# A change to a kernel

A Trainium2 kernel in raw Bass. Each change is traced through the code before it is run; then its result is given, and at the end why.

## The inputs

From the reference program:

~~~python
D_MODEL = 1024
BATCH = 1
SEQ = 256
DEPTH = 2
DEC_BATCH = 1
DEC_SEQ = 1024
PAST_LEN = 128
HEAD_DIM = 64
D_MIX = D_MODEL
D_DIL = 3 * D_MIX // 8
D_NA = D_MIX // 4
D_CONV = D_MIX - D_DIL - D_NA
N_DIL_HEADS = D_DIL // HEAD_DIM
N_NA_HEADS = D_NA // HEAD_DIM
D_IN = 3 * D_MIX
CONV_WIDTH = 3
DIL_BRANCHES = ((128, 1), (512, 4), (2048, 16))
DIL_BLOCK = 128
GRID_W = 64
NA_ROWS = 8
NA_COLS = 16
NA_COL_BLOCK = 16
NA_KEY_COLS = 32
ROPE_THETA = 10000.0
D_FF = -(-8 * D_MODEL // (3 * 256)) * 256
RMS_EPS = 1e-6
kernel_name = 'hybrid_bidir_conv_dilated_natten_encoder'
_drawn_inputs = setup_inputs
def setup_inputs(seed: int = 0) -> dict:
    key = jax.random.key(seed)
    ks = jax.random.split(key, 14)
    nrm = lambda k, shape, scale: jax.random.normal(k, shape, jnp.float32) * scale
    gain = lambda k: 1.0 + 0.05 * jax.random.normal(k, (DEPTH, D_MODEL), jnp.float32)
    return {
        'x_prompt': nrm(ks[0], (BATCH, SEQ, D_MODEL), 1.0),
        'x_sample': nrm(ks[1], (DEC_BATCH, DEC_SEQ, D_MODEL), 1.0),
        'g_pre_mix': gain(ks[2]),
        'w_in': nrm(ks[3], (DEPTH, D_MODEL, D_IN), D_MODEL ** -0.5),
        'conv_w': nrm(ks[4], (DEPTH, CONV_WIDTH, D_CONV), CONV_WIDTH ** -0.5),
        'rpb': nrm(ks[5], (DEPTH, N_NA_HEADS, 2 * NA_ROWS - 1, 2 * NA_COLS - 1), 0.2),
        'w_out': nrm(ks[6], (DEPTH, D_MIX, D_MODEL), D_MIX ** -0.5),
        'g_post_mix': gain(ks[7]),
        'g_pre_ffn': gain(ks[8]),
        'w_gate': nrm(ks[9], (DEPTH, D_MODEL, D_FF), D_MODEL ** -0.5),
        'w_up': nrm(ks[10], (DEPTH, D_MODEL, D_FF), D_MODEL ** -0.5),
        'w_down': nrm(ks[11], (DEPTH, D_FF, D_MODEL), D_FF ** -0.5),
        'g_post_ffn': gain(ks[12]),
    }
def setup_inputs(seed=0):
    import zlib
    import numpy as np
    out = dict(_drawn_inputs(seed))
    spreads = {}
    factors = {}
    for name, (base, spread) in spreads.items():
        noise = np.random.default_rng([zlib.crc32(name.encode()), seed]).standard_normal(out[name].shape)
        drawn = base * np.exp(spread * noise) if base else spread * noise
        out[name] = __import__('jax').numpy.asarray(drawn.astype(out[name].dtype))
    for name, factor in factors.items():
        out[name] = (out[name] * factor).astype(out[name].dtype)
    return out
~~~

## The kernel

This version passes the check below. Parts that the changes do not touch are left out, as marked.

~~~python
from contextlib import ExitStack
import numpy as np
import concourse.bass as bass
from concourse import mybir
F32 = mybir.dt.float32
F32R = mybir.dt.float32r
ALU = mybir.AluOpType
ACT = mybir.ActivationFunctionType
P = 128
DEPTH = 2
D = 1024
KT = D // P
S_SAMPLE, S_PROMPT = 1024, 256
T = S_SAMPLE + S_PROMPT
CHUNKS = ((0, 512), (512, 512), (1024, 256))
# ... lines 16 to 40 left out
N_DQ = sum(len(quads(u[3])) for u in DIL_UNITS)
N_NQ = sum(len(quads(u[3])) for u in NA_UNITS)
NU = len(DIL_UNITS)
LAST = 4
# ... lines 45 to 51 stand in the diff
                cw=1, cout=1, gated=2, convolved=2, **ATT),
    "na": dict(trip=1, unit=3, gained=3, group=9, tp=N_NQ, pth=N_NQ, ptl=N_NQ, cell=5, bias_in=4,
               **ATT),
    "out": dict(trip=7, unit=21, group=24, mload=6, mlast=3, mhi=24, mlo=24, **UPDATE),
    "ffn0": dict(cleared=1, unit=1, gained=1, group=3, gate=3, sig=3, sgr=3),
    "ffn": dict(trip=2, unit=6, gained=4, group=36, gate=6, sig=6, sgr=6, h=6, hh=6, hl=6),
    "ffn1": dict(unit=5, gained=3, group=33, gate=3, sig=3, sgr=3, h=6, hh=6, hl=6),
# ... lines 59 to 66 stand in the diff
EARLY = 3
ALL_STEPS = tuple(range(KT + 1))
def squares_out():
    order = []
    for c in range(NCH):
        for nb in range(KT):
            order.append(("y", c, nb))
            if c:
                order += [("x", c - 1, k) for k in STEPS[nb] if k < KT]
    return order + [("x", NCH - 1, k) for k in range(KT)]
def squares_upd():
# ... lines 78 to 81 left out
    return order + [(kind, c, k) for kind, c in (("y", 2), ("x", 1), ("x", 2)) for k in range(KT)]
class Squares:
    def __init__(self, order):
        self.sq = {e: n for n, e in enumerate(order)}
        added = [e for e in order if e[2]]
        self.add = {e: n for n, e in enumerate(added)}
    def last_add(self, kind, c):
        return self.add[kind, c, KT - 1] + 1
SQ_OUT, SQ_UPD = Squares(squares_out()), Squares(squares_upd())
# ... lines 91 to 97 stand in the diff
        self.names = {k for p in PER.values() for k in p} | set(SAME)
        for k in self.names:
            per = sum(PER[s].get(SAME.get(k, k), 0) * COUNT[s] for s in ORDER)
            self.base[k] = layer * per + FIRST.get(k, 0)
# ... lines 102 to 106 left out
    def after(self, section, times=1):
# ... lines 108 to 130 left out
def build(nc, x, w_in, w_out, w_gate, w_up, w_down, gains, conv_w, rpb, tables, small, mixed, out):
    with ExitStack() as ctx:
        at = [SCRATCH]
        def place(name, shape, dt=F32, offset=None):
            size = int(np.prod(shape[1:])) * 4
            if offset is None:
                offset, at[0] = at[0], at[0] + (size + 31) // 32 * 32
            return nc.alloc_sbuf_tensor_at(name, shape, dt, offset=offset)
# ... lines 139 to 141 left out
        RS = place("RS", [P, T])
        RAW = [place(f"RAW{s}", [P, KT, P]) for s in range(3)]
        WH, WL = [], []
# ... lines 145 to 148 left out
        EYE = place("EYE", [P, 2 * P + GRID_W])
        ident, ones, cmask = EYE[:, 0:P], EYE[:, P:2 * P], EYE[:, 2 * P:]
        GP = place("GP", [P, 2 * KT])
        GL = place("GL", [P, 3 * KT])
        EPSC = place("EPSC", [P, 1])
# ... lines 154 to 156 left out
        NM = STAT[:, 0:4]
# ... lines 158 to 163 left out
        KL = [place(f"KL{h}", [P, T], F32R) for h in range(2)]
# ... lines 165 to 169 left out
        YB = place("YB", [P, T])
# ... lines 171 to 178 left out
        PTL = [place("PTL0", [P, 2, 4, P], F32R, offset=w3 + 4096),
               place("PTL1", [P, 2, 4, P], F32R, offset=tab - 4096)]
        at[0] = base
        SQ = place("SQ", [P, 2, 512])
        SSY = place("SSY", [P, 512])
# ... lines 184 to 189 stand in the diff
        ML = place("ML", [P, KT, 512], F32R)
        YO = [place(f"YO{c}", [P, KT, 512]) for c in range(2)]
        assert at[0] <= 229247, at[0]
        at[0] = past_norms
        ACC = place("ACC", [P, KT, T])
        past_acc = at[0]
        HH = [place(f"HH{j}", [P, T], F32R) for j in range(2)]
        HL = [place(f"HL{j}", [P, T], F32R) for j in range(2)]
        SG = place("SG", [P, T])
        HT = place("HT", [P, 2, 512])
        assert at[0] <= 229247, at[0]
        ZO = place("ZO", [P, 2, D], offset=past_acc)
        XIN = place("XIN", [P, TILES, D], offset=past_norms)
        PS = ctx.enter_context(nc.psum_tensor("PS", [P, 8, 512], F32))
        def sem(name):
            return ctx.enter_context(nc.semaphore(name))
# ... lines 206 to 217 left out
        s_gained = sem("gained")
        s_hi = sem("hi")
        s_lo = sem("lo")
        s_group = sem("group")
        s_drained = sem("drained")
        s_xh = sem("xh")
        s_xl = sem("xl")
        s_sq = sem("sq")
# ... lines 226 to 231 stand in the diff
        s_cell = sem("cell")
        s_swap = sem("swap")
        s_stack_hi = sem("stack_hi")
        s_stack_lo = sem("stack_lo")
# ... lines 236 to 253 left out
        s_yout = sem("yout")
# ... lines 255 to 267 left out
        s_cout = sem("cout")
# ... lines 269 to 278 left out
        def _(sp):
# ... lines 280 to 282 left out
            def load(at, k, matrix, L, col, ring=0, apart=False):
                slot = (ring + k) % 3
                sp.wait_ge(s_lo, at["lo"] + (k - 2))
# ... lines 286 to 290 left out
            def load_down(at, k, L, row):
                slot = (1 + k) % 3
                sp.wait_ge(s_lo, at["lo"] + (k - 2))
# ... lines 294 to 296 left out
            with sp.Fori(0, DEPTH) as L:
                at = At(L)
                sp.wait_ge(s_gained, at["gained"])
# ... lines 300 to 303 left out
                sp.wait_ge(s_xl, at["xl"])
# ... lines 305 to 308 left out
                def dil_loads(b, j, following):
                    for k, part in enumerate((1, 2, 0)):
                        load(b, k, "in", L, j * P + (3 * D_DIL + 3 * D_NA + part * D_CONV))
                    sp.wait_ge(s_cell, b["cell"])
# ... lines 313 to 338 left out
                for c, (t0, n) in enumerate(CHUNKS):
                    if c == 0:
                        sp.wait_ge(s_scored, at["scored"])
                        sp.wait_ge(s_yout, 16 * (at["yout"] - 1))
                        sp.wait_ge(s_cout, 16 * at["cout"])
                    else:
                        sp.wait_ge(s_mlo, at["mlo"] + 8 * c)
                    for b0, b1, done in ((0, LAST, s_mload), (LAST + 1, KT, s_mload),
                                         (LAST, LAST + 1, s_mlast)):
                        if done is s_mlast:
                            sp.wait_ge(s_yout, 16 * at["yout"])
# ... lines 350 to 376 left out
        def _(pool):
# ... lines 378 to 393 left out
            def add_square(at, order, event, kind, c, i):
# ... lines 395 to 398 left out
                pool.wait_ge(s_sq, at["sq"] + (order.sq[kind, c, i] + 1))
                if i > 1:
                    pool.wait_ge(s_part, at["part"] + (order.add[kind, c, i - 1] + 1))
# ... lines 402 to 415 left out
            with pool.Fori(0, DEPTH) as L:
# ... lines 417 to 423 left out
                with pool.Fori(0, 3) as j:
# ... lines 425 to 432 left out
                    for k, (t0, n, o) in enumerate(CONV_PARTS):
                        pool.wait_ge(s_drained, b["drained"] + 15)
                        pool.wait_ge(s_cell, b["cell"] + 13)
                        nc.gpsimd.tensor_tensor(TC[:, o:o + n], TA[:, t0:t0 + n], TB[:, t0:t0 + n],
                                                ALU.mult).then_inc(s_gated, 1)
                    low(b, 4, 1)
                    low(b, 5, 2)
                    for t0, n, o in CONV_PARTS:
                        pool.wait_ge(s_drained, b["drained"] + 18)
                        pool.wait_ge(s_cell, b["cell"] + 16)
# ... lines 443 to 471 left out
                def scaled_gate(at, i, c):
                    t0, n = CHUNKS[c]
                    pool.wait_ge(s_sig, at["sig"] + (i + 1))
                    nc.gpsimd.tensor_tensor(SG[:, t0:t0 + n], SG[:, t0:t0 + n], RS[:, t0:t0 + n],
                                            ALU.mult).then_inc(s_sgr, 1)
# ... lines 477 to 502 left out
                for kind, c, i in SQ_UPD.sq:
                    if (kind, c, i) == ("y", 2, 0):
                        pool.wait_ge(s_joined, at["joined"] + KT)
# ... lines 506 to 511 left out
        def _(act):
            def high(at, k, slot_w, free, gained=None, ring=0):
# ... lines 514 to 516 left out
                else:
                    act.wait_ge(s_gained, at["gained"] + (gained + 1))
                act.wait_ge(s_group, at["group"] + free)
                nc.scalar.activation(WH[slot_w][:, :, :], RAW[slot][:, :, :], ACT.Copy) \
                    .then_inc(s_hi, 1)
            def square(at, order, event, src, kind, c, i):
                n = CHUNKS[c][1]
                if i == 0:
                    if (kind, c - 1) in event:
                        act.wait_ge(s_sumd, at["sumd"] + (event[kind, c - 1] + 1))
                    elif at is not START:
                        act.wait_ge(s_sumd, at["sumd"])
                    dst = SSUM[kind][:, 0:n]
                else:
                    k = order.add[kind, c, i]
                    if k >= 2:
                        act.wait_ge(s_part, at["part"] + (k - 1))
                    elif at is not START:
                        act.wait_ge(s_part, at["part"])
                    dst = SQ[:, k % 2, 0:n]
# ... lines 537 to 546 stand in the diff
                nc.scalar.activation(XH[:, i, t0:t0 + n], Y[:, i, t_y:t_y + n], ACT.Copy) \
                    .then_inc(s_xh, 1)
                square(at, order, EVENT, Y[:, i, t_y:t_y + n], "x", c, i)
            act.wait_ge(s_started, 1)
            for c, (t0, n) in enumerate(CHUNKS):
                for i in range(KT):
                    act.wait_ge(s_turned, 8 * c + i + 1)
# ... lines 554 to 560 stand in the diff
                nc.scalar.activation(QS[1][64:128, :], TA[64:128, 0:T], ACT.Copy) \
                    .then_inc(s_stack_hi, 1)
            def split_k(b, src_ready):
                src_ready()
                for h in range(2):
                    own = TB[64 * h:64 * h + 64, 0:T]
                    for half in (h, 1 - h):
                        nc.scalar.activation(KH[h][64 * half:64 * half + 64, :], own, ACT.Copy) \
                            .then_inc(s_stack_hi, 1)
            def swap_halves(b, src, group, cell):
                act.wait_ge(s_drained, b["drained"] + group)
                act.wait_ge(s_cell, b["cell"] + cell)
                for q in range(4):
                    o = q ^ 1
                    nc.scalar.activation(TC[32 * o:32 * o + 32, 0:T], src[32 * q:32 * q + 32, 0:T],
                                         ACT.Copy).then_inc(s_swap, 1)
            def split_v(b, parts):
                for g in parts:
# ... lines 579 to 581 left out
                    nc.scalar.activation(V[:, a:a + n, :, 0:HD], ps, ACT.Copy).then_inc(s_vh, 1)
            def attention(b, units, banks, beside):
                starts = quad_starts(units)
                def exp(u):
                    i, h, k0, nkt = units[u]
                    act.wait_ge(s_masked, b["masked"] + (u + 1))
                    nc.scalar.activation(PR[:, u % 2, 0:nkt * P], PR[:, u % 2, 0:nkt * P], ACT.Exp,
                                         scale=-1.0, bias=NM[:, u % 4:u % 4 + 1],
# ... lines 590 to 598 left out
                def y_block(i):
                    act.wait_ge(s_yt, b["yt"] + (i + 1))
                    if i == 0:
                        act.wait_ge(s_yout, 16 * b["yout"])
# ... lines 603 to 608 left out
                for u in range(NU + 2):
                    if u < NU:
                        for g, (a, n) in enumerate(quads(units[u][3])):
# ... lines 612 to 614 left out
                            nc.scalar.activation(
                                PTH[u % 2][:, g, 0:n, :].rearrange("p t q -> p (t q)"),
                                PS[:, 4 + g, 0:n * P], ACT.Copy).then_inc(s_pth, 1)
# ... lines 618 to 628 left out
            with act.Fori(0, DEPTH) as L:
# ... lines 630 to 633 left out
                with act.Fori(0, 3) as j:
                    b = at.body("dil", j)
                    swap_halves(b, TB, 3, 0)
                    split_k(b, lambda: act.wait_ge(s_cell, b["cell"] + 5))
                    high(b, 0, 0, 3, gained=0)
                    swap_halves(b, TA, 6, 5)
                    split_q(b, lambda: act.wait_ge(s_cell, b["cell"] + 10))
# ... lines 641 to 649 left out
                    act.dma_start(mixed[bass.ds(j + 5, 1), :, :].rearrange("b p n -> (b p) n"),
                                  TB[:, 0:T]).then_inc(s_cout, 16)
                at.step("dil", 3)
                with act.Fori(0, 2) as j:
                    b = at.body("na", j)
                    split_k(b, lambda: act.wait_ge(s_drained, b["drained"] + 3))
                    split_q(b, lambda: act.wait_ge(s_drained, b["drained"] + 6))
# ... lines 657 to 663 left out
                def unit_high(u):
                    if u < 24:
                        high(at, u - 3, u % 3, u - 2)
                    if u == 24:
                        high(ffn, 0, 0, -2, gained=0)
                def mixed_high(c):
                    t0, n = CHUNKS[c]
                    act.wait_ge(s_mload, 16 * (at["mload"] + 2 * (c + 1)))
                    act.wait_ge(s_group, at["group"] + 8 * c)
                    for i in MIXED_ORDER:
                        if i == LAST:
                            act.wait_ge(s_mlast, 16 * (at["mlast"] + (c + 1)))
                        nc.scalar.activation(MH[:, i, 0:n], MS[:, i, 0:n], ACT.Copy) \
                            .then_inc(s_mhi, 1)
                mixed_high(0)
                for c, (t0, n) in enumerate(CHUNKS):
                    for nb in range(KT):
                        act.wait_ge(s_drained, at["drained"] + (8 * c + nb + 1))
                        square(at, SQ_OUT, EVENT, YO[c % 2][:, nb, 0:n], "y", c, nb)
# ... lines 683 to 699 stand in the diff
                    act.wait_ge(s_gate, at["gate"] + (i + 1))
                    nc.scalar.activation(SG[:, t0:t0 + n], SG[:, t0:t0 + n], ACT.Silu) \
                        .then_inc(s_sig, 1)
                def hidden_high(at, i, t, c):
                    t0, n = CHUNKS[c]
                    act.wait_ge(s_h, at["h"] + (i + 1))
                    nc.scalar.activation(HH[t][:, t0:t0 + n], HT[:, i % 2, 0:n], ACT.Copy) \
# ... lines 707 to 727 left out
                high(at, 0, 1, -27, gained=0, ring=1)
                high(at, 1, 0, -24, gained=1, ring=1)
                for c in range(NCH):
                    hidden_high(at, c, 0, c)
                high(at, 2, 1, 3, gained=2, ring=1)
# ... lines 733 to 737 left out
                    hidden_high(at, 3 + c, 1, c)
                at.step("ffn1")
                for kind, c, i in SQ_UPD.sq:
# ... lines 741 to 751 stand in the diff
                at.step("upd")
            for i in range(TILES):
                act.wait_ge(s_zt, 2 * i + 2)
                if i >= 2:
                    act.wait_ge(zouts[i % 2], 16 * (i // 2))
                nc.scalar.activation(ZO[:, i % 2, 0:512], PS[:, (2 * i) % 4, :], ACT.Copy) \
                    .then_inc(s_zo, 1)
                nc.scalar.activation(ZO[:, i % 2, 512:1024], PS[:, (2 * i + 1) % 4, :], ACT.Copy) \
                    .then_inc(s_zo, 1)
        @block.vector
        def _(dve):
            def scale_out(b, g, dst, t0, n, bank, factor=None):
                dve.wait_ge(s_group, b["group"] + (g + 1))
# ... lines 765 to 770 left out
            def drain_unit(b, k, dst, factor=None):
# ... lines 772 to 774 left out
            def rope(b, X, block, factor):
                dve.wait_ge(s_tab, 16 * (b["tab"]))
                dve.wait_ge(s_swap, b["swap"] + 4 * (block + 1))
                dve.wait_ge(s_drained, b["drained"] + 3 * (block + 1))
# ... lines 779 to 783 left out
                dve.wait_ge(s_cell, b["cell"] + (5 * block + 4))
                nc.vector.tensor_tensor(X[:, 0:T], X[:, 0:T], TC[:, 0:T], ALU.add).then_inc(s_cell, 1)
# ... lines 786 to 807 left out
            def attention(b, units, banks, table, beside=None):
# ... lines 809 to 819 left out
                def normalise(u):
# ... lines 821 to 824 left out
                    nc.vector.scalar_tensor_tensor(YN[:, i % 2, h * HD:h * HD + HD],
                                                   PS[:, banks[u % 2], 0:HD],
                                                   RC[:, u % 4:u % 4 + 1], OT[:, u % 2, :],
                                                   ALU.mult, ALU.add).then_inc(s_y, 1)
# ... lines 829 to 831 left out
                for u in range(NU + 1):
                    if beside is not None:
                        beside(u)
                    if u < NU:
                        for g, (a, n) in enumerate(quads(units[u][3])):
                            dve.wait_ge(s_pth, b["pth"] + (starts[u] + g + 1))
                            high = PTH[u % 2][:, g, 0:n, :].rearrange("p t q -> p (t q)")
                            nc.vector.tensor_tensor(
                                PTL[u % 2][:, g, 0:n, :].rearrange("p t q -> p (t q)"),
                                PS[:, 4 + g, 0:n * P], high.bitcast(F32), ALU.subtract) \
# ... lines 842 to 844 left out
                    if u < NU:
                        dve.wait_ge(s_exped, b["exped"] + (u + 1))
                        nc.vector.reciprocal(RC[:, u % 4:u % 4 + 1], SM[:, u % 4:u % 4 + 1]) \
# ... lines 848 to 856 stand in the diff
                    dve.wait_ge(s_rstd, at["rstd"] + (EVENT["y", c] + 1))
                if k < KT:
                    z = Y[:, k, t_y:t_y + n]
                    nz = at["z"] + (16 * c + 2 * k)
                    nc.vector.scalar_tensor_tensor(z, z, GL[:, which * KT - KT + k:which * KT - KT + k + 1],
                                                   RT[:, 0:n], ALU.mult, ALU.mult).then_inc(s_z, 1)
                    dve.wait_ge(s_joined, at["joined"] + (8 * c + k + 1))
# ... lines 864 to 866 left out
                if k:
                    i = k - 1
                    dve.wait_ge(s_xh, at["xh"] + (8 * c + i + 1))
# ... lines 870 to 872 left out
            nc.vector.memset(EPSC[:, :], EPS).then_inc(s_started, 1)
# ... lines 874 to 878 left out
            for c, (t0, n) in enumerate(CHUNKS):
                for i in range(KT):
                    dve.wait_ge(s_sq, 8 * c + i + 1)
# ... lines 882 to 888 stand in the diff
            def na_table(i, h, nkt):
                if 2 <= i < 6:
                    return IB[:, h, :, :].rearrange("p r k -> p (r k)")
# ... lines 892 to 894 left out
            with dve.Fori(0, DEPTH) as L:
                at = At(L)
                at.step("layer0")
                with dve.Fori(0, 3) as j:
                    b = at.body("dil", j)
                    dve.wait_ge(s_rstd, b["rstd"])
                    dve.wait_ge(s_cout, 16 * b["cout"])
# ... lines 902 to 909 left out
                    def convolution(u):
# ... lines 911 to 920 left out
                        if u == 15:
                            dve.wait_ge(s_cw, 16 * (b["cw"] + 1))
                            dve.wait_ge(s_gated, b["gated"] + 2)
                            nc.vector.tensor_scalar(TA[:, 0:T + 1], TC[:, 1:T + 2], CW[:, 1:2],
                                                    None, ALU.mult).then_inc(s_cell, 1)
                        if u in (17, 19):
                            tap = {17: 0, 19: 2}[u]
                            dve.wait_ge(s_cell, b["cell"] + (14 if tap == 0 else 15))
                            nc.vector.scalar_tensor_tensor(TA[:, 0:T + 1], TC[:, tap:tap + T + 1],
                                                           CW[:, tap:tap + 1], TA[:, 0:T + 1],
                                                           ALU.mult, ALU.add).then_inc(s_cell, 1)
                    attention(b, DIL_UNITS, DIL_OUT, dil_table, convolution)
                at.step("dil", 3)
                with dve.Fori(0, 2) as j:
                    b = at.body("na", j)
                    dve.wait_ge(s_cout, 16 * b["cout"])
# ... lines 937 to 946 left out
                    dve.wait_ge(s_cell, b["cell"] + 1)
                    nc.vector.tensor_copy(IB[:, :, :, :], EB[:, :, 2:12, :]).then_inc(s_cell, 1)
                    dve.wait_ge(s_cell, b["cell"] + 2)
# ... lines 950 to 952 left out
                    dve.wait_ge(s_cell, b["cell"] + 5)
                    attention(b, NA_UNITS, NA_OUT, na_table)
                at.step("na", 2)
                for c, (t0, n) in enumerate(CHUNKS):
# ... lines 957 to 961 left out
                    for nb in range(KT):
                        dve.wait_ge(s_group, at["group"] + (8 * c + nb + 1))
                        if c == 2 and nb == 0:
                            dve.wait_ge(s_xl, at["xl"] + 8)
                        nc.vector.tensor_copy(YO[c % 2][:, nb, 0:n], PS[:, nb % 4, 0:n]) \
# ... lines 967 to 979 stand in the diff
                dve.wait_ge(s_sq, at["sq"] + 48)
                dve.wait_ge(s_rstd, at["rstd"] + 5)
                end_of_out = EVENT["x", 2]
                out_at = at.after("layer0", 0)
                at.step("out")
                def gate_out(at, g, i, c, bank, up_before):
                    t0, n = CHUNKS[c]
# ... lines 987 to 990 left out
                def hidden_out(at, g, i, t, c, bank, sgr):
                    t0, n = CHUNKS[c]
                    dve.wait_ge(s_group, at["group"] + (g + 1))
# ... lines 994 to 996 left out
                    nc.vector.tensor_tensor(HT[:, i % 2, 0:n], PS[:, bank, 0:n], SG[:, t0:t0 + n],
                                            ALU.mult).then_inc(s_h, 1)
# ... lines 999 to 1004 left out
                def down_out(at, g0, cleared, groups=range(3 * KT), turn=0):
                    for g in groups:
                        c, nb = divmod(g, KT)
                        t0, n = CHUNKS[c]
                        dve.wait_ge(s_group, at["group"] + (g0 + g + 1))
                        if g == 0:
                            dve.wait_ge(s_cleared, cleared)
                        nc.vector.tensor_tensor(ACC[:, nb, t0:t0 + n], ACC[:, nb, t0:t0 + n],
                                                PS[:, 5 + (g + turn) % 3, 0:n], ALU.add) \
# ... lines 1014 to 1020 stand in the diff
                at.step("ffn0")
                with dve.Fori(0, 10) as j:
                    b = at.body("ffn", j)
# ... lines 1024 to 1039 left out
                upd = at.after("ffn1")
                for k in range(KT):
                    down_out(at, 9, at["cleared"], (k,), 1)
                    nc.vector.tensor_tensor(X[:, k, 0:512], XL[:, k, 0:512].bitcast(F32),
# ... lines 1044 to 1062 stand in the diff
        @block.tensor
        def _(pe):
            def products(out, wh, wl, xh, xl, first, last):
                nc.tensor.matmul(out, wh, xh, start=first, stop=False)
                nc.tensor.matmul(out, wh, xl, start=False, stop=False)
                return nc.tensor.matmul(out, wl, xh, start=False, stop=last)
            def group(at, slot_w, g, bank, c, back=3):
                t0, n = CHUNKS[c]
                pe.wait_ge(s_drained, at["drained"] + (g - back + 1))
                for t in range(KT):
                    last = products(PS[:, bank, 0:n], WH[slot_w][:, t, :],
                                    WL[slot_w][:, t, :], XH[:, t, t0:t0 + n],
                                    XL[:, t, t0:t0 + n], t == 0, t == KT - 1)
                last.then_inc(s_group, 1)
            def project(at, k, slot_w, g, banks, x_from=None, back=3):
                pe.wait_ge(s_lo, at["lo"] + (k + 1))
                for c in range(NCH):
                    if x_from is not None:
                        pe.wait_ge(s_xl, x_from + 8 * (c + 1))
                    group(at, slot_w, g + c, banks[c], c, back)
            def sum_partitions(at, order, event, kind, c):
                n = CHUNKS[c][1]
# ... lines 1085 to 1093 stand in the diff
            for c, (t0, n) in enumerate(CHUNKS):
                for i in range(KT):
                    if 8 * c + i >= 4:
                        pe.wait_ge(s_xl, 8 * c + i - 3)
                    for j in range(n // P):
                        last = nc.tensor.transpose(PS[:, XBANKS[i % 4], j * P:(j + 1) * P],
# ... lines 1100 to 1105 stand in the diff
                        pe.wait_ge(s_vl, b["vl"] + 1)
                    for j in range(n):
                        t = a + j
                        last = nc.tensor.transpose(PS[:, bank, j * P:(j + 1) * P],
                                                   TA[:, t * P:(t + 1) * P], ident)
                    last.then_inc(s_vt, 1)
            def attention(b, units, banks, beside=None):
                starts = quad_starts(units)
                def scores(u):
# ... lines 1115 to 1118 left out
                    for a, n in quads(nkt):
# ... lines 1120 to 1122 left out
                        last = nc.tensor.matmul(bank, q, KL[h][:, keys], start=False, stop=True)
                    last.then_inc(s_scored, 1)
                def turn(u):
# ... lines 1126 to 1129 left out
                    for g, (a, n) in enumerate(quads(nkt)):
                        for j in range(n):
                            last = nc.tensor.transpose(
                                PS[:, 4 + g, j * P:(j + 1) * P],
                                PR[:, u % 2, (a + j) * P:(a + j + 1) * P], ident)
                        last.then_inc(s_tp, 1)
                def values(u):
# ... lines 1137 to 1143 left out
                    for g, (a, n) in enumerate(quads(nkt)):
                        pe.wait_ge(s_ptl, b["ptl"] + (starts[u] + g + 1))
                        for j in range(n):
                            v = V[:, k0 + a + j, h, :]
                            nc.tensor.matmul(o, PTH[u % 2][:, g, j, :], v, start=a + j == 0, stop=False)
                            last = nc.tensor.matmul(o, PTL[u % 2][:, g, j, :], v, start=False,
                                                    stop=a + j == nkt - 1)
                    last.then_inc(s_pv, 1)
                def turn_y(i):
                    pe.wait_ge(s_y, b["y"] + (2 * i + 2))
                    nc.tensor.transpose(PS[:, banks[1], 0:P], YN[:, i % 2, :], ident).then_inc(s_yt, 1)
                pe.wait_ge(s_stack_lo, b["stack_lo"] + 6)
                pe.wait_ge(s_drained, b["drained"] + 9)
# ... lines 1157 to 1175 left out
            with pe.Fori(0, DEPTH) as L:
                at = At(L)
                at.step("layer0")
                with pe.Fori(0, 3) as j:
# ... lines 1180 to 1182 left out
                    def convolution(u, part):
# ... lines 1184 to 1188 left out
                        if u % 2 == 0 and part == 0:
                            if c == 0:
                                pe.wait_ge(s_lo, b["lo"] + (1 + k))
                            pe.wait_ge(s_drained, b["drained"] + (9 + g))
                        for t in range(4 * (u % 2) + 2 * part, 4 * (u % 2) + 2 * part + 2):
                            last = products(PS[:, 7, 0:n], WH[k][:, t, :], WL[k][:, t, :],
                                            XH[:, t, t0:t0 + n], XL[:, t, t0:t0 + n], t == 0,
                                            t == KT - 1)
                        if u % 2 and part == 1:
                            last.then_inc(s_group, 1)
# ... lines 1199 to 1206 left out
                for c, (t0, n) in enumerate(CHUNKS):
                    for nb in range(KT):
                        u = 8 * c + nb
                        pe.wait_ge(s_lo, at["lo"] + (u - 3 + 1))
                        pe.wait_ge(s_drained, at["drained"] + (u - 3 + 1))
                        for k, t in enumerate(MIXED_ORDER):
                            if nb == 0:
                                pe.wait_ge(s_mlo, at["mlo"] + (8 * c + k + 1))
                            last = products(PS[:, nb % 4, 0:n], WH[u % 3][:, t, :],
# ... lines 1216 to 1233 stand in the diff
                    for g in groups:
                        c, nb = divmod(g, KT)
                        t0, n = CHUNKS[c]
                        if g == 0:
                            pe.wait_ge(s_lo, at["lo"] + (k + 2))
                        if nb == 0:
                            pe.wait_ge(s_hl, at["hl"] + (hl + c + 1))
                        pe.wait_ge(s_drained, at["drained"] + (g0 + g - 3 + 1))
                        for t in range(2):
                            last = products(PS[:, 5 + (g + turn) % 3, 0:n], WH[2 + t][:, nb, :],
                                            WL[2 + t][:, nb, :], HH[t][:, t0:t0 + n],
                                            HL[t][:, t0:t0 + n], t == 0, t == 1)
                        last.then_inc(s_group, 1)
# ... lines 1247 to 1254 left out
                project(at, 0, 1, 0, (3, 4, 5))
                project(at, 1, 0, 3, (0, 1, 2))
                project(at, 2, 1, 6, (3, 4, 5))
# ... lines 1258 to 1268 stand in the diff
            pe.wait_ge(s_xl, end["xl"])
            for i in range(TILES):
                for half in range(2):
# ... lines 1272 to 1274 left out
                    for j in range(4):
                        last = nc.tensor.transpose(PS[:, k % 4, j * P:(j + 1) * P],
                                                   ACC[:, 4 * half + j, i * P:(i + 1) * P], ident)
                    last.then_inc(s_zt, 1)
VBANKS = ((6, 0, 4), (7, 4, 4), (6, 8, 2))
DIL_OUT, NA_OUT = (6, 6), (6, 7)
XBANKS = (3, 5, 6, 7)
QKV_BANKS = ((0, 1, 2), (3, 4, 5), (0, 1, 2))
SUM_BANK = 4
# ... lines 1284 to 1313 left out
~~~

## The check

Each version is built for the chip and then run in the instruction-level simulator with its race detector on. The run must end, and the outputs must be finite and agree with the reference within bounds. A version can fail by a data race, a semaphore race, a deadlock, NaN or inf, wrong values, a read of memory that it has not written, or a refusal by the build. The simulator fills memory that was never written with NaN and refuses most reads of bytes that still belong to an earlier tile.

## Change 1, to the kernel above

~~~diff
--- before.py
+++ after.py
@@ -45,7 +45,7 @@
 MIXED_ORDER = (0, 1, 2, 3, 5, 6, 7, LAST)
 ATT = dict(scored=NU, masked=NU, exped=NU, pv=NU, o_tmp=NU, recip=NU, y=NU, yt=TILES, yb=TILES,
            yout=1, vt=3, vh=3, vl=3, stack_hi=6, stack_lo=6)
-UPDATE = dict(sq=48, part=42, sumd=6, rooted=6, rstd=6, joined=24, z=48, xh=24, xl=24)
+UPDATE = dict(sq=48, part=42, sumd=6, rooted=6, inverted=6, diag=6, spread=6, rstd=6, joined=24, z=48, xh=24, xl=24)
 PER = {
     "layer0": dict(gains=1, gmix=1, tab=1, trip=1, unit=3, gained=3),
     "dil": dict(trip=2, unit=6, gained=6, group=18, tp=N_DQ, pth=N_DQ, ptl=N_DQ, swap=8, cell=16,
@@ -59,8 +59,8 @@
     "upd": dict(trip=2, **UPDATE),
 }
 COUNT = {"layer0": 1, "dil": 3, "na": 2, "out": 1, "ffn0": 1, "ffn": 10, "ffn1": 1, "upd": 1}
-FIRST = dict(group=9, gained=1, drained=6, lo=3, cell=1, yout=1, cout=1, sq=24, part=21, sumd=3, rooted=3,
-             rstd=3, xh=24, xl=24)
+FIRST = dict(group=9, gained=1, drained=6, lo=3, cell=1, yout=1, cout=1, sq=24, part=21, sumd=3, rooted=3, inverted=3,
+             diag=3, spread=3, rstd=3, xh=24, xl=24)
 SAME = {"hi": "unit", "lo": "unit", "drained": "group"}
 ORDER = list(PER)
 STEPS = ((), (0, 1), (2, 3), (4, 5), (6,), (7,), (8,), ())
@@ -91,7 +91,8 @@
 SQ_IN = Squares([("x", c, k) for c in range(NCH) for k in range(KT)])
 EVENT = {("y", c): 2 * c for c in range(NCH)} | {("x", c): 2 * c + 1 for c in range(NCH)}
 EVENT_IN = {("x", c): c for c in range(NCH)}
-START = dict.fromkeys(("sq", "part", "sumd", "rooted", "rstd", "xh", "xl"), 0)
+START = dict.fromkeys(("sq", "part", "sumd", "rooted", "inverted", "diag", "spread", "rstd",
+                       "xh", "xl"), 0)
 class At:
     def __init__(self, layer):
         self.base = {}
@@ -184,6 +185,8 @@
         SSX = place("SSX", [P, 512])
         SSUM = {"y": SSY, "x": SSX}
         RT = place("RT", [P, 512])
+        DG = place("DG", [P, 4, P])
+        RM = place("RM", [P, 4])
         past_norms = at[0]
         MS = place("MS", [P, KT, 512])
         MH = place("MH", [P, KT, 512], F32R)
@@ -226,6 +229,9 @@
         s_part = sem("part")
         s_sumd = sem("sumd")
         s_rooted = sem("rooted")
+        s_inverted = sem("inverted")
+        s_diag = sem("diag")
+        s_spread = sem("spread")
         s_rstd = sem("rstd")
         s_joined = sem("joined")
         s_z = sem("z")
@@ -537,10 +543,16 @@
                 nc.scalar.activation(dst, src, ACT.Square).then_inc(s_sq, 1)
             def root(at, event, n):
                 act.wait_ge(s_sumd, at["sumd"] + (event + 1))
-                if event or at is not START:
-                    act.wait_ge(s_rstd, at["rstd"] + event)
-                nc.scalar.activation(RT[:, 0:n], PS[:, SUM_BANK, 0:n], ACT.Sqrt, scale=1.0 / D,
-                                     bias=EPSC[:, 0:1]).then_inc(s_rooted, 1)
+                nc.scalar.activation(RM[:, 0:n // P], PS[:, SUM_BANK, 0:n // P], ACT.Sqrt,
+                                     scale=1.0 / D, bias=EPSC[:, 0:1]).then_inc(s_rooted, 1)
+            def keep(at, event, dst):
+                act.wait_ge(s_spread, at["spread"] + (event + 1))
+                nc.scalar.activation(dst, PS[:, SUM_BANK, 0:dst.shape[1]], ACT.Copy) \
+                    .then_inc(s_rstd, 1)
+            def settle(at, event, kind, c):
+                t0, n = CHUNKS[c]
+                root(at, event[kind, c], n)
+                keep(at, event[kind, c], RT[:, 0:n] if kind == "y" else RS[:, t0:t0 + n])
             def new_high(at, order, Y, t_y, c, i):
                 t0, n = CHUNKS[c]
                 act.wait_ge(s_z, at["z"] + 16 * c + 2 * (i + 1))
@@ -554,7 +566,7 @@
                     nc.scalar.activation(XH[:, i, t0:t0 + n], PS[:, XBANKS[i % 4], 0:n], ACT.Copy) \
                         .then_inc(s_xh, 1)
                     square(START, SQ_IN, EVENT_IN, PS[:, XBANKS[i % 4], 0:n], "x", c, i)
-                root(START, c, n)
+                settle(START, EVENT_IN, "x", c)
             def split_q(b, src_ready):
                 src_ready()
                 nc.scalar.activation(QS[0][0:64, :], TA[0:64, 0:T], ACT.Copy).then_inc(s_stack_hi, 1)
@@ -683,17 +695,20 @@
                         if nb == KT - 1 and c + 1 < NCH:
                             mixed_high(c + 1)
                         unit_high(8 * c + nb + 3)
+                        if c == 2 and nb == 0:
+                            keep(at, EVENT["x", 0], RS[:, 0:512])
                         if c and nb == 0:
-                            root(at, EVENT["y", c - 1], CHUNKS[c - 1][1])
+                            settle(at, EVENT, "y", c - 1)
                         for k in STEPS[nb] if c else ():
                             if k < KT:
                                 new_high(at, SQ_OUT, YO[(c - 1) % 2], 0, c - 1, k)
                     if c:
                         root(at, EVENT["x", c - 1], CHUNKS[c - 1][1])
-                root(at, EVENT["y", 2], CHUNKS[2][1])
+                keep(at, EVENT["x", 1], RS[:, 512:1024])
+                settle(at, EVENT, "y", 2)
                 for k in range(KT):
                     new_high(at, SQ_OUT, YO[0], 0, 2, k)
-                root(at, EVENT["x", 2], CHUNKS[2][1])
+                settle(at, EVENT, "x", 2)
                 at.step("out")
                 def silu(at, i, c):
                     t0, n = CHUNKS[c]
@@ -741,11 +756,11 @@
                     t0, n = CHUNKS[c]
                     if (kind, c, i) in (("y", 1, EARLY), ("y", 2, 0), ("x", 2, 0)):
                         before = {("y", 1): 0, ("y", 2): 1, ("x", 2): 2}[kind, c]
-                        root(at, EVENT["y", before], CHUNKS[before][1])
+                        settle(at, EVENT, "y", before)
                     if kind == "x":
                         new_high(at, SQ_UPD, ACC, t0, c, i)
                         if i == KT - 1:
-                            root(at, EVENT["x", c], n)
+                            settle(at, EVENT, "x", c)
                     else:
                         act.wait_ge(s_drained, at["drained"] + (8 * c + i + 1 - 24))
                         square(at, SQ_UPD, EVENT, ACC[:, i, t0:t0 + n], "y", c, i)
@@ -848,9 +863,14 @@
                             .then_inc(s_recip, 1)
                     if u >= 1:
                         normalise(u - 1)
-            def one_over(at, event, dst):
+            def one_over(at, event, n):
+                k = n // P
                 dve.wait_ge(s_rooted, at["rooted"] + (event + 1))
-                nc.vector.reciprocal(dst, RT[:, 0:dst.shape[1]]).then_inc(s_rstd, 1)
+                nc.vector.reciprocal(RM[:, 0:k], RM[:, 0:k]).then_inc(s_inverted, 1)
+                dve.wait_ge(s_inverted, at["inverted"] + (event + 1))
+                nc.vector.tensor_tensor(DG[:, 0:k, :], ident.unsqueeze(1).to_broadcast([P, k, P]),
+                                        RM[:, 0:k].unsqueeze(2).to_broadcast([P, k, P]),
+                                        ALU.mult).then_inc(s_diag, 1)
             def step(at, Y, t_y, c, k, which):
                 t0, n = CHUNKS[c]
                 if k == 0:
@@ -882,7 +902,7 @@
                     nc.vector.tensor_tensor(XL[:, i, t0:t0 + n], PS[:, XBANKS[i % 4], 0:n],
                                             XH[:, i, t0:t0 + n].bitcast(F32), ALU.subtract) \
                         .then_inc(s_xl, 1)
-                one_over(START, c, RS[:, t0:t0 + n])
+                one_over(START, c, n)
             def dil_table(i, h, nkt):
                 t = i if i < 8 else i - 8
                 return TAB[:, 896 - P * t:896 - P * t + nkt * P]
@@ -967,13 +987,13 @@
                             .then_inc(s_drained, 1)
                         if nb == 0:
                             if c == 2:
-                                one_over(at, EVENT["x", 0], RS[:, 0:512])
+                                one_over(at, EVENT["x", 0], 512)
                             if c:
-                                one_over(at, EVENT["y", c - 1], RT[:, 0:CHUNKS[c - 1][1]])
+                                one_over(at, EVENT["y", c - 1], CHUNKS[c - 1][1])
                         for k in STEPS[nb] if c else ():
                             step(at, YO[(c - 1) % 2], 0, c - 1, k, 1)
-                one_over(at, EVENT["x", 1], RS[:, 512:1024])
-                one_over(at, EVENT["y", 2], RT[:, 0:CHUNKS[2][1]])
+                one_over(at, EVENT["x", 1], 512)
+                one_over(at, EVENT["y", 2], CHUNKS[2][1])
                 for k in ALL_STEPS:
                     step(at, YO[0], 0, 2, k, 1)
                 dve.wait_ge(s_xl, at["xl"] + 24)
@@ -1014,7 +1034,7 @@
                             .then_inc(s_drained, 1)
                 for c in range(NCH):
                     if c == 2:
-                        one_over(out_at, end_of_out, RS[:, 1024:T])
+                        one_over(out_at, end_of_out, CHUNKS[2][1])
                         dve.wait_ge(s_rstd, at["rstd"])
                     gate_out(at, c, c, c, c, None)
                 nc.vector.memset(ACC[:, :, :], 0.0).then_inc(s_cleared, 1)
@@ -1044,19 +1064,18 @@
                                             XH[:, k, 0:512].bitcast(F32), ALU.add) \
                         .then_inc(s_joined, 1)
                 down_out(at, 9, at["cleared"], range(KT, KT + EARLY), 1)
-                one_over(upd, EVENT["y", 0], RT[:, 0:512])
+                one_over(upd, EVENT["y", 0], 512)
                 for k in range(2 * KT - EARLY):
                     down_out(at, 9, at["cleared"], (KT + EARLY + k,), 1)
                     if k <= KT:
                         step(upd, ACC, 0, 0, k, 3)
                 for c in (1, 2):
                     t0, n = CHUNKS[c]
-                    pt, pn = CHUNKS[c - 1]
-                    one_over(upd, EVENT["x", c - 1], RS[:, pt:pt + pn])
-                    one_over(upd, EVENT["y", c], RT[:, 0:n])
+                    one_over(upd, EVENT["x", c - 1], CHUNKS[c - 1][1])
+                    one_over(upd, EVENT["y", c], n)
                     for k in ALL_STEPS:
                         step(upd, ACC, t0, c, k, 3)
-                one_over(upd, EVENT["x", 2], RS[:, 1024:T])
+                one_over(upd, EVENT["x", 2], CHUNKS[2][1])
                 dve.wait_ge(s_xl, upd["xl"] + 24)
                 at.step("ffn1")
                 at.step("upd")
@@ -1085,9 +1104,18 @@
                 pe.wait_ge(s_sq, at["sq"] + 1)
                 pe.wait_ge(s_part, at["part"] + order.last_add(kind, c))
                 if event[kind, c] or at is not START:
-                    pe.wait_ge(s_rooted, at["rooted"] + event[kind, c])
-                nc.tensor.matmul(PS[:, SUM_BANK, 0:n], ones, SSUM[kind][:, 0:n], start=True,
-                                 stop=True).then_inc(s_sumd, 1)
+                    pe.wait_ge(s_rstd, at["rstd"] + event[kind, c])
+                for j in range(n // P):
+                    last = nc.tensor.matmul(PS[:, SUM_BANK, j:j + 1],
+                                            SSUM[kind][:, j * P:(j + 1) * P], ones[:, 0:1],
+                                            start=True, stop=True)
+                last.then_inc(s_sumd, 1)
+            def spread(at, event, kind, c):
+                n = CHUNKS[c][1]
+                pe.wait_ge(s_diag, at["diag"] + (event[kind, c] + 1))
+                nc.tensor.matmul(PS[:, SUM_BANK, 0:n], ones,
+                                 DG[:, 0:n // P, :].rearrange("p k q -> p (k q)"), start=True,
+                                 stop=True).then_inc(s_spread, 1)
             pe.sem_inc(s_group, 9)
             pe.wait_ge(s_consts, 16)
             pe.wait_ge(s_xin, 16 * TILES)
@@ -1100,6 +1128,7 @@
                                                    XIN[:, t0 // P + j, i * P:(i + 1) * P], ident)
                     last.then_inc(s_turned, 1)
                 sum_partitions(START, SQ_IN, EVENT_IN, "x", c)
+                spread(START, EVENT_IN, "x", c)
             def turn_v(b):
                 for g, (bank, a, n) in enumerate(VBANKS):
                     if g == 2:
@@ -1216,18 +1245,24 @@
                                             WL[u % 3][:, t, :], MH[:, t, 0:n], ML[:, t, 0:n],
                                             k == 0, k == KT - 1)
                         last.then_inc(s_group, 1)
+                        if c == 2 and nb == 0:
+                            spread(at, EVENT, "x", 0)
                         if c and nb == 0:
                             sum_partitions(at, SQ_OUT, EVENT, "y", c - 1)
+                            spread(at, EVENT, "y", c - 1)
                     if c:
                         sum_partitions(at, SQ_OUT, EVENT, "x", c - 1)
                 ffn = at.after("out")
                 pe.wait_ge(s_lo, ffn["lo"] + 1)
                 group(ffn, 0, 0, 0, 0)
+                spread(at, EVENT, "x", 1)
                 sum_partitions(at, SQ_OUT, EVENT, "y", 2)
+                spread(at, EVENT, "y", 2)
                 group(ffn, 0, 1, 1, 1)
                 pe.wait_ge(s_xl, ffn["xl"])
                 group(ffn, 0, 2, 2, 2)
                 sum_partitions(at, SQ_OUT, EVENT, "x", 2)
+                spread(at, EVENT, "x", 2)
                 at.step("out")
                 at.step("ffn0")
                 def down(at, k, g0, hl, groups=range(3 * KT), turn=0):
@@ -1258,11 +1293,14 @@
                 upd = at.after("ffn1")
                 down(at, 3, 9, 3, range(KT + EARLY), 1)
                 sum_partitions(upd, SQ_UPD, EVENT, "y", 0)
+                spread(upd, EVENT, "y", 0)
                 down(at, 3, 9, 3, range(KT + EARLY, 3 * KT), 1)
                 sum_partitions(upd, SQ_UPD, EVENT, "x", 0)
+                spread(upd, EVENT, "x", 0)
                 for c in (1, 2):
-                    sum_partitions(upd, SQ_UPD, EVENT, "y", c)
-                    sum_partitions(upd, SQ_UPD, EVENT, "x", c)
+                    for kind in ("y", "x"):
+                        sum_partitions(upd, SQ_UPD, EVENT, kind, c)
+                        spread(upd, EVENT, kind, c)
                 at.step("ffn1")
                 at.step("upd")
             end = At(DEPTH)
~~~

### Trace

1. Hunks in order.
 - `UPDATE`, `FIRST` and `START` gain `inverted`, `diag` and `spread`: 6 per update, 3 at the start.
 - SBUF gains `DG` [P,4,P] and `RM` [P,4] before `past_norms`. Three semaphores are added.
 - ACT: `root` reads PS bank 4, columns 0:n/128, into `RM` and loses its `s_rstd` wait. `keep` copies bank 4 into `RT` or `RS` and raises `s_rstd`. `settle` is both.
 - ACT call sites change in start, out and upd.
 - DVE: `one_over` inverts `RM` in place and builds `DG`, with its call sites adapted.
 - PE: `sum_partitions` becomes n/128 one-column matmuls and waits on `s_rstd`. `spread` multiplies `ones` by `DG` into bank 4, with its call sites added.

2. Values. For n=512, matmul j has stationary `SSUM[kind][:, j*P:(j+1)*P]` and moving `ones[:, 0:1]`, giving out [128,1] in column j. Since a matmul is `lhsT.T @ rhs`, partition m of column j holds the sum for token 128j+m. `RM` becomes sqrt(sum/1024+eps), then its inverse. `DG[p,k,q] = ident[p,q]*RM[p,k]`. `ones.T @ DG` at column 128k+q is `RM[q,k]` on every partition, the row the old code made. For n=256, k=2 and `keep` reads 256 columns. The values agree.

3. Does each `start=True` destroy the preceding column? The Trainium skill's PSUM page says that it clears bits over the bank, not data. Nothing accumulates here: columns 0..3 are disjoint and each is written once. Closed.

4. Operand legality. Stationary is 128x128, moving is 1, 256 or 512 columns, and output is fp32 within one bank. All operands are F32, as `ones` and `SSUM` were. DVE reads `ident` and `RM` from SBUF and writes SBUF. `keep` reads PSUM on ACT and writes fp32 SBUF.

5. Counts. One event raises `sumd`, `rooted`, `inverted`, `diag`, `spread` and `rstd` once each. Start has 3 events, matching `FIRST`; out and upd have 6 each, matching `UPDATE`. `START` carries the three new keys. `self.names` is built from `PER`, so `At` covers them. Each semaphore has one incrementing engine; `s_rstd` moved wholly from DVE to ACT.

6. Is `root` safe without its old wait? `RM` was last read by the previous `DG` build. The chain is: `DG` build raises `s_diag`; `spread` waits for it; `keep` waits on `s_spread` and raises `s_rstd`; the next sum has `pe.wait_ge(s_rstd, at["rstd"] + event[kind, c])`; `root` waits on that sum's `s_sumd`. The same chain orders `DG` reuse after the previous `spread`, and bank 4 reuse after the previous `keep`. Within an event, `spread` overwrites bank 4 only after `diag`, hence after `rooted`. DVE orders `RM` to `DG` by its own `s_inverted` wait.

7. Out, by hand.
 - c=1, nb=0: PE finishes group 8, sums y0 (event 0, waits `rstd` at base), then waits for diag 1. ACT runs `unit_high(11)`, needing group 9 of a one-based count, already raised, then `root`. DVE drains group 8 and runs `one_over`. PE spreads and ACT keeps.
 - End of c=1: PE sums x0 (event 1, `rstd` base+1 present) and ACT roots x0.
 - c=2, nb=0: DVE `one_over` x0, PE `spread` x0, ACT `keep` x0, so `rstd` reaches base+2. The y1 sum waits for exactly that. `settle` y1 follows on ACT, matching `one_over` y1 on DVE. No cycle.
 - Tail: PE runs sum x1, `group(ffn,0,0,...)`, spread x1, sum y2 (`rstd` base+4, from keep x1), spread y2. ACT has root x1, keep x1, settle y2; DVE has x1, y2. The orders agree.

8. x2 is split over the section boundary. PE waits in `spread(x,2)` for diag, which DVE issues after `gate_out` for c=0 and 1. Those need groups 0 and 1, already issued by PE ahead of `group(ffn,0,2,...)`. DVE then waits `s_rstd` at the ffn0 base, which ACT's `settle(x,2)` supplies before any silu. No deadlock.

9. `RT` is now written by ACT while DVE reads it. Can keep y1 overtake y0's scaling? ACT has passed `new_high` for k=0..7 of chunk 0, whose last wait is `z + 16`, before c=2. All `RT` readers have therefore finished. Forward, `step` at k==0 waits `rstd + event + 1`.

10. `RS` is also written by ACT. DVE's wait for y1 (base+3) covers keep x0, `rstd + 5` covers x1, and the `at["rstd"]` wait before `gate_out` c=2 covers x2. Pool's `scaled_gate` follows `s_sig`, which follows the DVE gate. Next layer, `dve.wait_ge(s_rstd, b["rstd"])` covers all.

11. Bank 4 after x2. In the next layer, QKV banks (3,4,5) take group 4 behind the `s_lo` wait in `project`, and ACT's `high` for those weights follows `settle(x,2)`; keep x2 has ended. The `ffn` loop's project banks are left out. `high` for its next weights follows `settle(x,2)` on ACT, and the third drain follows DVE's `rstd` wait.

12. Upd. PE completes 11 down groups, then sum and spread y0. DVE has drained those 11 before `one_over(upd, y0)`. ACT's squares y1 0..2 need 11 drains, then `settle` y0. Afterwards PE's order x0, y1, x1, y2, x2 equals DVE's. ACT has settle x0 after its highs (the order's head is left out), y1 at ("y",2,0), x1 at its i=7, y2 at ("x",2,0), then x2. The old loop had the same event order; no inversion appears.

13. Start. Per chunk: transposes, sum, spread. DVE's `one_over` follows only that chunk's `XL` work, and ACT's `settle` follows its squares. `XIN` begins after `DG`, so it does not collide.

14. Space. `DG` takes 2048 bytes and `RM` 32: 2080 more, moving `ML`/`YO` toward 229247. The total cannot be formed because `SCRATCH` and several placements are left out.

15. Overlay. `DG` lies 10240 bytes past `base`, in the area attention reuses. In out, its first write follows group 8, after attention and the output DMAs. At the next layer, DVE's rewrites follow the `rstd` wait. `RT`, adjacent, was also live after the last `s_xl`. Which attention buffer now shares `DG` is left out, so an early DMA there is a residual doubt.

16. Weighing. No printed line gives a fault. The riskiest access is ACT writing `RT`/`RS` and reusing bank 4. It closes with `pe.wait_ge(s_rstd, at["rstd"] + event[kind, c])` and the `s_z` wait in `new_high`. The unseen space total and overlay remain; the forecast is a pass.

Verdict before the run: it passes the check (chance of passing: 83 in 100).

### Result

The version deadlocked.

~~~text
DeadlockException: Deadlock detected!
simulate(): machine quiescent with 25 timeline(s) still parked — deadlock:
  Core 0: ACT waits for PE, PE waits for ACT.
  The program has branches, so an instruction said to be still to come may never run.
  Core 0: ACT is stuck at I-3291 (Activation, kernel.py:543): sumd (Sem121) is 5 and must be >= 6. PE I-9268 (Matmult, kernel.py:1109) adds 1 on each pass of its loop, and PE is stuck in that loop at I-9555; 11 more instructions would add to it.
  Core 0: PE is stuck at I-9555 (Matmult, ke
~~~

## Trying a fix

The message stops ACT at line 543, the `ACT.Square` in `square`, with `sumd` at 5 against 6; PE's own line is cut. In layer 0's out section `sumd` starts at 3, and y0 and x0 make 5. `square(y, 2, 0)` waits for `at["sumd"] + EVENT["y", 1] + 1`, that is 6, before reusing `SSY`. The missing increment is the y1 sum at line 1109, which now waits for `rstd` base+2. Only `keep` of x0 supplies that, and the change puts it after this same square and `unit_high`. Step 7 missed the square's wait. Keep x0 must precede the square. Moving it keeps the bank 4 protection in `sum_partitions`. The other printed sites place each `keep` ahead of the `sumd` wait that depends on it.

~~~diff
--- before.py
+++ after.py
@@ -692,10 +692,10 @@
                     for nb in range(KT):
                         act.wait_ge(s_drained, at["drained"] + (8 * c + nb + 1))
+                        if c == 2 and nb == 0:
+                            keep(at, EVENT["x", 0], RS[:, 0:512])
                         square(at, SQ_OUT, EVENT, YO[c % 2][:, nb, 0:n], "y", c, nb)
                         if nb == KT - 1 and c + 1 < NCH:
                             mixed_high(c + 1)
                         unit_high(8 * c + nb + 3)
-                        if c == 2 and nb == 0:
-                            keep(at, EVENT["x", 0], RS[:, 0:512])
                         if c and nb == 0:
                             settle(at, EVENT, "y", c - 1)
~~~

The moved `keep` needs only spread x0. That needs PE's group for c=2, nb=0 and DVE's diagonal, whose root ACT issued at the end of c=1. Its `rstd` then lets the y1 sum run and frees the square. No count, buffer or placement changes. The remaining risk is what the deadlock hid: the left-out attention buffer over `DG`, or a wait in the later out and upd sections. Their printed orders agree, so a pass is likely. Chance of passing: 80 in 100.

The patched version passed the check.

The run confirms that `keep` of x0 ahead of the square ends the deadlock, and that the space total and the `DG` overlay hold in the simulator; the patched version was not run on a chip. It cures the fault and leaves the change whole. On ACT the square and `unit_high(19)` now stand behind `keep` of x0, and so behind x0's inversion and spread. The first try's check of the other sites reaches printed lines only; the head of `squares_upd` is left out.

## Why change 1 failed

The rule comes from the code's in-order streams and semaphore waits: an engine must not wait for an increment that depends on an instruction standing later in its own stream. The Trainium skill's page on debugging hangs lists unsatisfiable waits as a cause, so a chip would hang too (not run).

The earlier code waited on `s_rooted`, and ACT's root of x0 at the end of the second chunk had already met it.

The trace in hindsight. Step 7 went wrong. For the third chunk it lists "DVE `one_over` x0, PE `spread` x0, ACT `keep` x0, so `rstd` reaches base+2" and ends "No cycle". It took ACT to be free to reach `keep`. Its numbers are right: the y1 sum does need base+2.

Two printed places would have shown the fault: the `s_sumd` wait in `square` at i == 0, and the `nb` loop, where the `square` call precedes the added `keep`.

Step 6 followed what the new `s_rstd` wait protects, but not which ACT instructions precede its increment. Step 16's "No printed line gives a fault" is false as well. It then offered that wait as a line that closes the riskiest access, when it is one edge of the deadlock. Step 12 checked the update's event order with the squares partly in view; the failure comes earlier, in the out section. The space total and the overlay, which steps 14 to 16 left open, did not fail in the patched version's run.

To carry over. When a wait is moved to a semaphore that another engine raises later, list every wait that engine meets before the increment, unchanged instructions included, and check that none needs, directly or through another engine, the work held by the moved wait.
